# A change to a kernel

A Trainium2 kernel in raw Bass. Each change is traced through the code before it is run; then its result is given, and at the end why.

## The inputs

From the reference program:

~~~python
D_MODEL = 1024
BATCH = 1
SEQ = 512
DEPTH = 2
CHUNK = 64
N_META = 16
EPS = 1e-6
GLA_HEADS = 4
GLA_DV = D_MODEL // 2 // GLA_HEADS
GLA_DK = GLA_DV // 2
GLA_LOWRANK = 16
GLA_TAU = 16.0
FOX_DH = 64
FOX_HEADS = D_MODEL // 2 // FOX_DH
Q_BLOCK = 128
FORGET_BIAS_INIT = 4.0
D_FF = 128 * (-(-8 * D_MODEL // (3 * 128)))
CONV_W = 3
GLA_WIDTH = GLA_HEADS * GLA_DV
FOX_WIDTH = FOX_HEADS * FOX_DH
MIX_WIDTH = GLA_WIDTH + FOX_WIDTH
IN_SIZES = (GLA_HEADS * GLA_DK, GLA_HEADS * GLA_DK, GLA_WIDTH, GLA_WIDTH, GLA_LOWRANK,
            FOX_WIDTH, FOX_WIDTH, FOX_WIDTH, FOX_HEADS)
N_IN = sum(IN_SIZES)
DEPTH_2 = 1
N_HEADS = 8
HEAD_DIM = 128
ATTN_WIDTH = N_HEADS * HEAD_DIM
N_IDX_HEADS = 8
IDX_DIM = 64
TOPK_MAX = 256
CONV_WIDTH = D_MODEL
CONV_K = 3
D_FF_2 = ((8 * D_MODEL // 3 + 255) // 256) * 256
IDX_SCALE = (N_IDX_HEADS ** -0.5) * (IDX_DIM ** -0.5)
PROJ_WIDTH = int(sum(_PROJ_SIZES))
PROJ_SPLITS = [int(s) for s in np.cumsum(_PROJ_SIZES)[:-1]]
def setup_inputs(seed=0):
    out = dict(first_inputs(seed))
    for name, value in second_inputs(seed + 1).items():
        if name != "x":
            out[name + "_2"] = value
    return out
def setup_inputs(seed=0):
    import zlib
    import numpy as np
    out = dict(_drawn_inputs(seed))
    spreads = {}
    factors = {'gla_norm': 3.904, 'norm_mix_g_2': 2.725, 'norm_ffn_g_2': 11.273, 'norm_final_g_2': 8.027}
    for name, (base, spread) in spreads.items():
        noise = np.random.default_rng([zlib.crc32(name.encode()), seed]).standard_normal(out[name].shape)
        drawn = base * np.exp(spread * noise) if base else spread * noise
        out[name] = __import__('jax').numpy.asarray(drawn.astype(out[name].dtype))
    for name, factor in factors.items():
        out[name] = (out[name] * factor).astype(out[name].dtype)
    return out
~~~

## The kernel

This version passes the check below. Parts that the changes do not touch are left out, as marked.

~~~python
from collections import deque
from contextlib import ExitStack
from itertools import zip_longest
import numpy as np
import concourse.bass as bass
from concourse import mybir
F32 = mybir.dt.float32
F32R = mybir.dt.float32r
BF16 = mybir.dt.bfloat16
ALU = mybir.AluOpType
ACT = mybir.ActivationFunctionType
AX = mybir.AxisListType
# ... lines 13 to 20 left out
FULL = [(0, 0, 264), (1, 264, 264)]
# ... lines 22 to 25 left out
NW = 2
WMAX = 11 * 128
QSCALE = 128 ** -0.5
IDX_SCALE = (8 ** -0.5) * (64 ** -0.5)
# ... lines 30 to 44 stand in the diff
        if n + 2 < len(pairs):
            nx = pairs[n + 1]
            out += [(jj, 6), (nx, 1), (jj, 7), (nx, 2), (nx, 5), (jj, 3), (jj, 4)]
        elif n + 2 == len(pairs):
            nx = pairs[n + 1]
            out += [(jj, 6), (nx, 1), (jj, 7), (nx, 2), (nx, 5), (jj, 3), (nx, 6), (jj, 4), (nx, 7), (nx, 3), (nx, 4)]
    return out
def tiles():
    out = []
    def fm(role, name, layer, c0, nk=8, k0=0, cols=128):
        out.append(((name, layer, k0, nk, [(c0, cols)]), role))
    def tm(role, name, layer, c0, cols):
        step = 1024 // cols
        for k in range(0, 8, step):
            out.append(((name, layer, k, step, [(c0, cols)]), role + (k // step,)))
    def gated(f, half, u, g, pair, extra):
        name, layer, c0 = u
        plain = SEVEN[f] * (1 - half) if f in SEVEN else 11
        for jj in range(plain):
            fm(pair + (half, jj) + extra[0], name, layer, c0 + 128 * (11 * half + jj))
            fm(extra[2] + (half, jj) + extra[1], g[0], g[1], g[2] + 128 * (11 * half + jj))
        for jj, p in by_seven(plain):
            of, k0 = {1: (u, 0), 2: (u, 4), 5: (g, 0), 6: (g, 4), 7: (g, 0), 4: (u, 4), 3: (g, 4)}[p]
            fm(("seven", f, half, jj, p), of[0], of[1], of[2] + 128 * (11 * half + jj), nk=4, k0=k0)
# ... lines 69 to 91 left out
        for half in range(2):
# ... lines 93 to 118 left out
    for half in range(2):
# ... lines 120 to 126 left out
def vec_plan():
    cols, at = [], 0
# ... lines 129 to 133 left out
    for l in range(2):
        add(("attn", l), "attn_norm", (l,), 1024)
        add(("ffn", l), "ffn_norm", (l,), 1024)
# ... lines 137 to 146 left out
    add("ffn2", "norm_ffn_g_2", (0,), 1024)
    add("final2", "norm_final_g_2", (), 1024)
    return cols, at
PLAN = tiles()
ROLE = [role for _, role in PLAN]
SIZE = [nk * sum(n for _, n in cols) for (_, _, _, nk, cols), _ in PLAN]
WIDE = [sum(n for _, n in cols) for (_, _, _, _, cols), _ in PLAN]
AT = {role: i for i, role in enumerate(ROLE)}
# ... lines 155 to 157 left out
def parts_of(role):
    if role[0] in REALS or role[:2] == ("down", 1):
        return REAL
    if role[:2] == ("up", 1):
# ... lines 162 to 178 stand in the diff
        place[i] = at
        size = 512 if role[0] == "seven" else WMAX
# ... lines 181 to 188 stand in the diff
    for i, role in enumerate(ROLE):
        if role[0] == "seven":
            if n % NR != NR - 1:
                n += NR - 1 - n % NR
            at[i], size, ring[i] = 512 * k, 512, SMALL[k]
            k = (k + 1) % 11
        else:
            at[i], size, ring[i] = WMAX * (n % NR), WMAX, n % NR
            n += 1
        times[ring[i]] = times.get(ring[i], 0) + 1
        count[i] = times[ring[i]]
        before[i] = max(last[at[i]:at[i] + size])
        last[at[i]:at[i] + size] = [i] * size
    return at, before, ring, count
def weight_places():
    entries, at, sums_at, made, ready, size, sums = [], {}, {}, [], {}, 0, 0
    for i, (entry, role) in enumerate(PLAN):
        if role[0] != "seven":
            at[i] = size
            entries.append(entry)
            size += 128 * SIZE[i]
        elif ROLE[i - 1][0] != "seven":
            f, half, first = role[1:4]
            pairs = range(first, 11)
            block = 65536 * len(pairs)
            blocks = {}
            for p in (1, 5, 2, 3):
                blocks[p] = size, False
                for jj in pairs:
                    entries.append(PLAN[AT["seven", f, half, jj, p]][0])
                    if p != 5:
                        at[AT["seven", f, half, jj, p]] = size
                    size += 65536
            own = blocks[5]
# ... lines 223 to 250 stand in the diff
        i = state["next"]
# ... lines 252 to 265 stand in the diff
            for pair in zip_longest(later, splits):
                todo.extend(x for x in pair if x)
        else:
            todo.extend(splits + later)
            drain()
        return i
    def drip():
        if todo:
            what = todo.popleft()
            step(*what)
            if what[0] == "rest" and what[2] == REST_PARTS.get(ROLE[what[1]][0], 1) - 1:
                after_rest(what[1])
    def drain():
        while todo:
            drip()
    def flush():
        drain()
        todo.extend(("rest", i, q) for i in rests for q in range(REST_PARTS.get(ROLE[i][0], 1)))
# ... lines 284 to 286 left out
        role = ROLE[i]
# ... lines 288 to 312 left out
    def fm(hook=None, at=1, hold=False, before={}, early=()):
        i = take()
        for what in early:
            drip()
            step(*what)
        if early:
            let_go()
        nk = PLAN[i][0][3]
        for k in range(nk):
            if hook and k == at:
                step(*hook)
            if k in before:
                step(*before[k])
            step("mm", i, k, k + 1)
            if k < nk - 1:
                yield
        held.append(i)
        if not hold:
            let_go()
        yield
    def tm(hook=None):
# ... lines 334 to 346 left out
    def run(fg, bg=(), rate=lambda: 1.0):
        due, back, alive = 0.0, iter(bg), True
        for _ in fg:
            drip()
            due += rate()
            while alive and due >= 1.0:
                due -= 1.0
                try:
                    if next(back) == "blocked":
# ... lines 356 to 359 left out
        for _ in back:
            pass
        state["spread"] = False
    pieces = deque()
    def seven():
        last = ()
        while ROLE[state["next"]][0] == "seven":
            i = state["next"]
            _, f, half, jj, p = ROLE[i]
            if ROLE[i - 1][0] != "seven":
# ... lines 370 to 378 stand in the diff
                last = deque(last_operands(f))
            if last:
                step(*last.popleft())
                step(*last.popleft())
            step("prod7", f, half, jj, p)
            step({1: "p1st", 2: "c11", 5: "p5th", 6: "u2nd", 7: "c22", 3: "c12", 4: "c21"}[p], f, half, jj)
            if p == 3 and f < 2:
                pieces.append(("conv7", f, half, jj, 1))
            if p == 4:
                pieces.extend([("conv7", f, half, jj, 0)] if f < 2 else [])
                pieces.extend(("%s7" % what, f, half, jj) for what in ("silu", "gate", "hidh", "hidl"))
            yield
        while pieces:
# ... lines 392 to 400 left out
    def short_split():
        assert ROLE[state["split"]][0] == "out"
        step("split", state["split"], 0, 1)
        state["split"] += 1
    def attention(l):
        step("zeros", l)
        state["spread"] = True
        whole = AT["whole", l, 6]
        late = []
        def fg():
            if l:
                first = take()
# ... lines 413 to 417 left out
            else:
                yield from fm(hold=True)
                first = take()
# ... lines 421 to 556 left out
        run(fg(), bg(), lambda: RATE_FOX if "out" in done else RATE_OUT if "state" in done else RATE_STATE)
        step("mixin", l, 7)
        for i in whole, whole + 1:
            step("mm", i, 7, 8)
            step("evac", i)
        ffn = "ffn", l
        for j in range(6):
            i = state["next"]
            state["next"] += 1
# ... lines 566 to 568 left out
            if j in (0, 2):
                step("split", state["split"], 0, 1)
                state["split"] += 1
            step("evac", i)
            if j:
                prep(ffn, j - 1)
        for j in range(5, 8):
            prep(ffn, j)
    def ffn_conv(l):
        step("pads", l)
        def fg():
            for half in range(2):
# ... lines 581 to 590 stand in the diff
                        step("meta2")
                    yield from seven()
                for _ in range(8):
                    yield from fm()
        run(fg())
    def index_and_conv():
        step("idxpads")
        state["spread"] = True
        def fg():
            yield from fm(hook=("rmsmid",), at=7, hold=True)
            yield from fm(early=[("midln",), ("midexp",)], before={4: ("rmsend",)})
            for j in range(1, 4):
                yield from fm(before={3: ("iw",)} if j == 2 else {})
            for _ in range(24):
                yield from fm()
            while "scored" not in done:
                yield
            step("rtok", ("mid",))
            yield from tm()
            yield from tm()
            for _ in range(16):
                yield from fm()
        base = state["next"]
        def bg():
            while ("qi", 3) not in done or state["next"] < base + 6:
# ... lines 616 to 629 left out
    def heads():
# ... lines 631 to 641 left out
        def bg():
            for s in range(34):
# ... lines 644 to 647 left out
                if s < 32:
                    if s % 4 == 0:
                        while ("dq", s // 4) not in done:
# ... lines 651 to 662 left out
        run(fg(), bg(), lambda: RATE_HEADS)
    def plain(n):
        def fg():
            for _ in range(n):
                yield from fm()
        run(fg())
    def ffn_gate():
        def fg():
            for half in range(2):
# ... lines 672 to 680 stand in the diff
                for _ in range(8 - half):
                    yield from fm()
        run(fg())
        final()
    def final():
# ... lines 686 to 688 left out
        step("last", 0)
# ... lines 690 to 695 left out
        step("last", 1)
# ... lines 697 to 701 left out
    for j in range(8):
        step("prep", ("attn", 0), j)
        if j in (0, 3):
            step("split", 0, j // 3, 2)
# ... lines 706 to 725 left out
        for _ in range(16):
# ... lines 727 to 732 left out
STEPS = schedule()
# ... lines 734 to 747 left out
SPLIT_DONE, HIGH_DONE, _n = {}, {}, 0
# ... lines 749 to 761 left out
def square_adds():
    n, out = 0, {}
    for s in STEPS:
# ... lines 765 to 768 left out
SQ_ADD = square_adds()
def banks():
    out, g = {}, 0
    for i, role in enumerate(ROLE):
        if role[0] == "seven":
            first = AT[role[:4] + (1,)]
            if i == first:
                out[i], g = g, 1 - g
            else:
                out[i] = out[first]
# ... lines 779 to 783 left out
        if role[0] not in TOKEN_MAJOR:
            g = 1 - g
    return out
BANK = banks()
FIRST = {"ffglr", "ki"}
SUMS_DVE = count_of(("c11", "c22", "c12"))
SUMS_ACT = count_of(("p1st", "p5th", "u2nd", "c21"))
SUMS_IN = count_of(("norm7", "sum7"))
def first_of_stage(role):
    return (role[0] == "ki" or (role[0] == "gq" and role[2] == 0) or role[:1] + role[2:] in (("part", 0), ("whole", 6))
            or (role[0] == "up" and role[2:] == (0, 0, 0)) or (role[0] in ("down", "d2") and role[-1] == 0)
            or (role[0] in ("yc", "ya", "mo") and role[1] == 0) or role == ("u2", 0, 0))
def fox_round(l, w, r):
    return 9 * (4 * l + w // 4) + 2 * (w % 4) + r
def fox_rounds(w):
    return 3 if w % 4 == 3 else 2
def nth7(f, half, jj):
    return 11 * (2 * f + half) + jj
def hid_tile(m, f, jj):
    if f == 2:
        return m.hid2H[:, jj, :], m.hid2L[:, jj, :], m.Gt[:, jj % 2, :]
    o = NM if f else 0
    return m.hidH[:, jj, o:L], m.hidL[:, jj, o:L], m.Av[:, 2 * (jj % 2) + 1, o:L]
def halves(ap):
    return ap.rearrange("p (a b) -> p a b", a=2)
def flat(ap):
    return ap.rearrange("p a b -> p (a b)")
def hid_nth(role):
    if role[0] in ("up", "down"):
        return (2 * role[1] + role[2]) * 11
# ... lines 814 to 820 left out
class Signals:
    def __init__(self, nc, ctx):
        def new(name):
            return ctx.enter_context(nc.semaphore(name))
        self.ring = [new(f"ring{i}") for i in range(NR + 7)]
# ... lines 826 to 829 left out
        self.chunk = new("chunk")
# ... lines 831 to 838 left out
        self.w_hi, self.a_hi, self.square, self.rms = new("w_hi"), new("a_hi"), new("square"), new("rms")
# ... lines 840 to 847 left out
        self.conv0, self.gate, self.hid_hi = new("conv0"), new("gate"), new("hid_hi")
        self.sums_act, self.seven_hi = new("sums_act"), new("seven_hi")
# ... lines 850 to 853 left out
        self.w_lo, self.a_lo, self.sq_dve, self.dve = new("w_lo"), new("a_lo"), new("sq_dve"), new("dve")
# ... lines 855 to 858 left out
        self.last, self.sq_half = new("last"), new("sq_half")
        self.k_lo, self.q_lo = new("k_lo"), new("q_lo")
        self.la, self.kd, self.state, self.mix_gla, self.gated_mix = new("la"), new("kd"), new("state"), new("mix_gla"), new("gated_mix")
        self.fsum, self.f_max, self.f_norm, self.mix_fox = new("fsum"), new("f_max"), new("f_norm"), new("mix_fox")
        self.f_meta = new("f_meta")
        self.taps, self.gated, self.hid_lo = new("taps"), new("gated"), new("hid_lo")
# ... lines 865 to 868 left out
        self.final_pool, self.made = new("final_pool"), new("made")
        self.consts, self.pool, self.sel, self.meta_pool = new("consts"), new("pool"), new("sel"), new("meta_pool")
        self.kzero, self.idxzero, self.vzero = new("kzero"), new("idxzero"), new("vzero")
class Memory:
# ... lines 873 to 889 left out
        self.after = sb("after", [128, 128])
# ... lines 891 to 918 left out
            self.S = sb("S", [128, 9, 2, 128], F32, c)
# ... lines 920 to 944 left out
            self.Hs = sb("Hs", [128, 4, L + 2], F32, c)
# ... lines 946 to 960 left out
                sb("rest", [128, 8 * 512 + 4 * L - 5 * 1024], F32, c1)
# ... lines 962 to 1004 left out
        half, k = {1: (0, 0), 2: (0, 4), 8: (1, 0), 4: (1, 4)}[p]
# ... lines 1006 to 1008 left out
        n, at = STAGE[f][1], {5: 0, 6: 1, 7: 2, 3: 3}[p]
# ... lines 1010 to 1027 left out
    def psum(self, i, rows=slice(0, 128)):
        parts, g = parts_of(ROLE[i]), self.pair(i)
# ... lines 1030 to 1037 left out
def pe_program(nc, m, s):
# ... lines 1039 to 1042 left out
        if role[0] in ("part", "whole") and k < 4:
# ... lines 1044 to 1046 left out
        if role[0] in ("down",):
# ... lines 1048 to 1055 left out
    def wait_operand(role, k):
        if role[0] == "gq":
            e.wait_ge(s.a_lo, OPERAND["prep", ("attn", role[1]), k])
        elif role[0] == "part":
            e.wait_ge(s.a_lo, OPERAND["mixin", role[1], k])
        elif role[0] == "whole":
            if k >= 6:
                e.wait_ge(s.a_lo, OPERAND["mixin", role[1], k])
        elif role[0] == "up":
            e.wait_ge(s.a_lo, OPERAND["prep", ("ffn", role[1]), k])
        elif role[0] == "u2":
            e.wait_ge(s.a_lo, OPERAND["prep", ("ffn2",), k])
# ... lines 1068 to 1071 left out
        elif role[0] in ("down", "d2"):
            e.wait_ge(s.hid_lo, hid_nth(role) + k + 1)
        elif role[0] == "yc":
            e.wait_ge(s.z_lo, k + 1)
        elif role[0] == "mo":
# ... lines 1077 to 1084 stand in the diff
        if role[0] in ("down", "d2"):
            k0 = 0
        M = min(w, 128)
        wh = m.high(i)[:, 0:nk * w].rearrange("p (k n) -> p k n", n=w)
        wl = m.low(i)[:, 0:nk * w].rearrange("p (k n) -> p k n", n=w)
        if ka == 0:
# ... lines 1091 to 1096 left out
            if token_major[g]:
                n, first = token_major[g]
                e.wait_ge(s.tm_act, 2 * n - (1 if first else 0))
                e.wait_ge(s.tm_dve, 2 * n - (1 if first else 0))
                token_major[g] = None
            filled[g] = NTH["evac", i]
        for k in range(ka, kb):
# ... lines 1104 to 1107 left out
            kx = k - 2 if role[0] in ("part", "whole") and 2 <= k < 4 else k0 + k
            for c, (a, b) in enumerate(((wh, xh), (wh, xl), (wl, xh))):
# ... lines 1110 to 1112 left out
        if kb == nk:
            done.then_inc(s.chunk, 1)
    def prod7(f, half, jj, p):
# ... lines 1116 to 1136 left out
        e.wait_ge(s.w_lo, SPLIT_DONE[i][0])
# ... lines 1138 to 1144 left out
        done.then_inc(s.chunk, 1)
    def mmhalf(i, half, k):
        role, g = ROLE[i], BANK[i]
# ... lines 1148 to 1157 left out
        if k == 10:
            done.then_inc(s.chunk, 1)
# ... lines 1160 to 1163 left out
    def tm(i, j):
        role = ROLE[i]
        name, c, cols = role[0], role[-1], WIDE[i]
        nk = 1024 // cols
        n = TM_NTH[role[:-1]]
        out = token_major_bank(m, i, j)
        if c == 0:
            if j == 0:
# ... lines 1172 to 1175 left out
                elif name == "gk":
                    e.wait_ge(s.rms, RMS["rms", ("attn", role[1])])
# ... lines 1178 to 1191 left out
        for kk in range(nk):
# ... lines 1193 to 1195 left out
            if j == 0:
                if kk == 0:
                    e.wait_ge(s.ring[RING[i]], 16 * LOADED[i])
# ... lines 1199 to 1212 left out
        if j == 4:
            done.then_inc(s.chunk, 1)
        elif k == 7 and j:
            done.then_inc(s.tm_mm, 1)
    def ffp(l):
# ... lines 1218 to 1221 left out
        e.wait_ge(s.w_lo, SPLIT_DONE[i][-1])
# ... lines 1223 to 1232 left out
        done.then_inc(s.chunk, 1)
# ... lines 1234 to 1240 left out
    def rms(key):
# ... lines 1242 to 1253 left out
    def rtok(key):
        if key == ("mid",):
            e.wait_ge(s.relu, 32)
            e.wait_ge(s.rms, RMS["rmsmid",])
        else:
            e.wait_ge(s.rms, RMS["rms", key])
        for j, (t0, _) in enumerate(TOK):
# ... lines 1261 to 1349 left out
        for tq, lo, nk, at in pieces:
# ... lines 1351 to 1356 left out
        for at, mt in diagonal:
# ... lines 1358 to 1374 left out
        for q, (hh, at) in enumerate(tiles):
# ... lines 1376 to 1389 left out
        at = NM if i == 1 else 0
        tiles = [(0, 0, 0, NM, True, True)] * (i == 1)
        tiles += [(j, j + (i == 1), at, 128, j == 0, j == i) for j in range(i + 1)]
        for q, (j, t, at, nq, first, last) in enumerate(tiles):
# ... lines 1394 to 1412 left out
    def iscore(i, h):
# ... lines 1414 to 1423 left out
        parts = [(0, 0, end)] if end <= 512 else FULL
# ... lines 1425 to 1441 left out
    def ds(n):
# ... lines 1443 to 1450 left out
        parts = [(0, 0, end)] if end <= 512 else FULL
# ... lines 1452 to 1472 left out
    for _ in range(WARM):
# ... lines 1474 to 1476 left out
    parts = {"mm": mm, "prod7": prod7, "ffp": ffp, "ffsel": ffsel, "mmhalf": mmhalf, "rmshalf": rmshalf, "tm": tm, "rms": rms, "rmsmid": rmsmid, "rtok": rtok, "gz": gz, "gb": gb, "gdec": gdec, "gst": gst,
             "go": go, "gn": gn, "ft": ft, "fs": fs, "fo": fo, "nsum": nsum, "iw": iw, "is": iscore, "dt": dt, "ds": ds,
             "do": do}
    for kind, *args in STEPS:
        if kind in parts:
            parts[kind](*args)
def act_program(nc, m, s, XT):
# ... lines 1484 to 1487 left out
    BLOCKS = ((0,), (1, 2), (3, 4))
    def lnexp():
        if table["set"] != "lnexp":
# ... lines 1491 to 1500 stand in the diff
            elif i not in PLACE:
                e.wait_ge(s.fo, 32 * (ROLE[i][1] + 1))
        e.activation(m.high(i)[:, c], m.raw(i)[:, c], ACT.Copy).then_inc(s.w_hi, 1)
    def operand_high(out, h, g):
        e.activation(out, h, ACT.Copy, scale=g).then_inc(s.a_hi, 1)
    def prep(key, j):
# ... lines 1507 to 1512 left out
        elif key[0] == "ffn":
            e.wait_ge(s.psum, NTH["evac", AT["out" if j < 6 else "whole", key[1], j]])
            if j >= 6:
                e.wait_ge(s.chunk, AT["out", key[1], 5] + 1)
        elif key == ("ffn2",):
            e.wait_ge(s.psum, NTH["evac", AT["mo", j]])
        t0 = NM if key == ("ffn2",) else 0
        operand_high(m.aH[:, j, t0:L], m.hT[:, j, t0:L], m.vc(key if len(key) == 2 else "ffn2", j))
    def sq(key, j):
        t0 = NM if key in (("ffn2",), ("final",)) else 0
# ... lines 1523 to 1542 left out
    def ffc(l):
        i = AT["ffglr", l]
        e.wait_ge(s.chunk, i + 1)
        e.activation(halves(m.osq[:, :]), m.pair(i)[:, :, 0:264], ACT.Copy).then_inc(s.ffc, 1)
    def rms(key):
# ... lines 1548 to 1550 left out
        e.wait_ge(s.rms_mm, RMS["rms", key])
# ... lines 1552 to 1554 left out
        e.activation(out, out, ACT.Exp, scale=-0.5).then_inc(s.rms, 1)
    def last(half):
# ... lines 1557 to 1559 left out
        e.wait_ge(s.last, half + 1)
# ... lines 1561 to 1596 left out
    def midexp():
        e.wait_ge(s.mid, 2)
        e.activation(m.rbc[:, :], m.rbc[:, :], ACT.Exp, scale=-0.5).then_inc(s.rms, 1)
# ... lines 1600 to 1602 left out
    def tmout(i, j):
        if j % 2:
            return
        role, w = ROLE[i], WIDE[i]
# ... lines 1607 to 1618 left out
        if j == 4:
            e.wait_ge(s.chunk, i + 1)
# ... lines 1621 to 1624 left out
    def rest(i, q):
        role = ROLE[i]
# ... lines 1627 to 1653 left out
        elif role[0] == "up":
            _, l, half, jj, which = role
# ... lines 1656 to 1661 left out
            e.activation(av, m.Hs[:, slot, 2 + o:L + 2], ACT.Identity, scale=m.vc(("cw", l, 2), col),
                         bias=m.vc(("cb", l), col)).then_inc(s.conv0, 1)
            if which:
                table["set"] = "other"
                e.wait_ge(s.taps, 2 * n + 2)
                e.activation(av, av, ACT.Silu).then_inc(s.gate, 1)
                if half and jj == 0:
                    e.wait_ge(s.chunk, AT["down", l, 0, 7] + 1)
# ... lines 1670 to 1709 left out
        elif role[0] == "g2":
            _, half, jj = role
# ... lines 1712 to 1715 left out
            if half and jj == 0:
                e.wait_ge(s.chunk, AT["d2", 0, 7] + 1)
            e.wait_ge(s.gated, n + 1)
            e.activation(m.hid2H[:, jj, :], m.Gt[:, b, :], ACT.Copy).then_inc(s.hid_hi, 1)
    def high7(f, p):
        e.wait_ge(s.seven_in, SUMS_IN["norm7", f, 7] if p in (1, 2, 4) else SUMS_IN["sum7", f, p])
        if p in (7, 3, 4):
            e.wait_ge(s.chunk, AT["seven", f, 0, SEVEN[f], 1])
        e.activation(m.seven_operand(f, p)[0], m.seven_source(f, p), ACT.Copy).then_inc(s.seven_hi, 1)
    def p1st(f, half, jj):
        i, n, nth = AT["seven", f, half, jj, 1], STAGE[f][1], nth7(f, half, jj)
        e.wait_ge(s.chunk, i + 1)
        if f == 2:
            if nth >= 2:
                e.wait_ge(s.gated, nth - 1)
        elif nth >= 2:
            e.wait_ge(s.taps, 2 * nth - 2)
        e.activation(m.pair_out(f, jj, 0)[:, 0:n], m.G[BANK[i]][:, 0, 0:n], ACT.Copy).then_inc(s.sums_act, 1)
    def p5th(f, half, jj):
        i, n, nth = AT["seven", f, half, jj, 5], STAGE[f][1], nth7(f, half, jj)
        e.wait_ge(s.chunk, i + 1)
        if f == 2 and nth >= 2:
            e.wait_ge(s.hid_lo, nth - 1)
        e.activation(m.pair_out(f, jj, 1)[:, n:2 * n], m.G[BANK[i]][:, 1, 0:n], ACT.Copy).then_inc(s.sums_act, 1)
    def u2nd(f, half, jj):
        i, n = AT["seven", f, half, jj, 6], STAGE[f][1]
        e.wait_ge(s.chunk, i + 1)
        e.activation(m.pair_out(f, jj, 1)[:, 0:n], m.G[BANK[i]][:, 0, 0:n], ACT.Copy).then_inc(s.sums_act, 1)
    def c21(f, half, jj):
        i, n = AT["seven", f, half, jj, 4], STAGE[f][1]
        e.wait_ge(s.chunk, i + 1)
        e.activation(m.pair_out(f, jj, 0)[:, n:2 * n], m.G[BANK[i]][:, 0, 0:n], ACT.Copy).then_inc(s.sums_act, 1)
    def conv7(f, half, jj, which):
        n, col, slot = nth7(f, half, jj), 11 * half + jj + NFF * which, 2 * (jj % 2) + which
        o = NM if f else 0
        if which:
# ... lines 1752 to 1757 left out
        e.activation(m.Av[:, slot, o:L], m.Hs[:, slot, 2 + o:L + 2], ACT.Identity, scale=m.vc(("cw", f, 2), col),
                     bias=m.vc(("cb", f), col)).then_inc(s.conv0, 1)
    def silu7(f, half, jj):
        table["set"] = "other"
        if f == 2:
            e.wait_ge(s.sums_dve, SUMS_DVE["c12", f, half, jj])
            e.activation(m.Gt[:, jj % 2, :], m.Gt[:, jj % 2, :], ACT.Silu, scale=-1.0).then_inc(s.gate, 1)
            return
        n = nth7(f, half, jj)
        av = m.Av[:, 2 * (jj % 2) + 1, NM if f else 0:L]
        e.wait_ge(s.taps, 2 * n + 1)
        e.activation(av, av, ACT.Silu).then_inc(s.gate, 1)
    def hidh7(f, half, jj):
        high, low, product = hid_tile(m, f, jj)
        if half and jj == 0:
            e.wait_ge(s.chunk, AT[("d2", 0, 7) if f == 2 else ("down", f, 0, 7)] + 1)
        e.wait_ge(s.gated, nth7(f, half, jj) + 1)
        e.activation(high, product, ACT.Copy).then_inc(s.hid_hi, 1)
    def evac(i):
        role = ROLE[i]
# ... lines 1778 to 1783 left out
    def mixin(l, k):
# ... lines 1785 to 1792 left out
        if k == 4:
            e.wait_ge(s.chunk, AT["fq", l, 3] + 1)
        operand_high(mix_tile(m, k)[0], m.mixT[:, k, :], 1.0)
    def attin(h):
# ... lines 1797 to 1799 left out
        if h == 2:
            e.wait_ge(s.chunk, AT["ga", 7] + 1)
# ... lines 1802 to 1920 left out
    parts = {"high7": high7, "p1st": p1st, "p5th": p5th, "u2nd": u2nd, "c21": c21, "conv7": conv7, "silu7": silu7, "hidh7": hidh7, "split": split, "prep": prep, "xm": xm, "gains": gains, "ffc": ffc, "sq": sq, "rms": rms, "prepmid": prepmid, "last": last, "rmshalf": rmshalf, "rmsmid": rmsmid, "rmsend": rmsend, "midln": midln, "midexp": midexp,
             "tmout": tmout, "rest": rest, "evac": evac, "mixin": mixin, "attin": attin, "gz": gz, "gb": gb, "gdec": gdec,
             "go": go, "gn": gn, "fsum": fsum, "ft": ft, "fs": fs, "fo": fo, "nsq": nsq, "nsum": nsum, "is": iscore, "dt": dt,
             "ds": ds, "do": do}
# ... lines 1925 to 1930 stand in the diff
    return high[:, kx, :], low[:, kx, :]
def token_major_out(m, role, j):
    if role[0] == "vv":
        return m.vv[:, j, 512 * role[1]:512 * role[1] + 512]
# ... lines 1935 to 1940 left out
    return m.G[BANK[i] if j < 3 else 1 - BANK[i]][:, (j - 1) % 2, :]
def dve_program(nc, m, s):
    e = nc.vector
    X = m.X
# ... lines 1945 to 1951 stand in the diff
            if l:
                e.wait_ge(s.chunk, AT["ffglr", 0] + 1)
            else:
                e.wait_ge(s.inputs, 32)
            gain = m.vc(("attn", l), 0, 8).rearrange("p (k n) -> p k n", n=1).broadcast_to([128, 8, 32])
            e.tensor_tensor(m.wg[:, :, :], m.raw(i)[:, 0:256].rearrange("p (k n) -> p k n", n=32), gain,
                            ALU.mult).then_inc(s.w_lo, 1)
            return
        e.wait_ge(s.w_hi, HIGH_DONE[i][q])
        e.tensor_tensor(m.low(i)[:, c], m.raw(i)[:, c], m.high(i)[:, c].bitcast(F32), ALU.subtract).then_inc(s.w_lo, 1)
    def gains():
        e.wait_ge(s.vecs, 16)
        e.tensor_tensor(m.gains[:, :], m.vc("final", 0, 8), m.vc("mix2", 0, 8), ALU.mult).then_inc(*own.one())
        for f in range(2):
            for t in range(3 if f in SEVEN else 0):
                w = m.vc(("cw", f, t), NFF + SEVEN[f], NFF - SEVEN[f])
# ... lines 1968 to 1972 left out
    def prep(key, j):
        if key == ("attn", 0) and j == 0:
            e.wait_ge(s.inputs, 32)
        t0 = NM if key == ("ffn2",) else 0
# ... lines 1977 to 2014 left out
    def add(key, j):
        squares = m.squares if key[0] == "ffn" else m.mixT
        to, by = ((0, 1), (2, 3), (4, 5), (6, 7), (0, 2), (4, 6), (0, 4))[j - 1]
        first = SQ_ADD[key, 1]
        if j < 5:
            e.wait_ge(s.square, max(NTH["sq", key, 0], NTH["sq", key, 2 * j - 1]))
        else:
            e.wait_ge(s.sq_dve, first - 1 + (2, 4, 6)[j - 5])
# ... lines 2023 to 2040 left out
    def tmout(i, j):
        role, n, w = ROLE[i], TM_NTH[ROLE[i][:-1]], WIDE[i]
        if j == 0:
# ... lines 2044 to 2048 left out
            first = 2 if w == 512 else 1
# ... lines 2050 to 2064 left out
    def scaled(i, out, rows=slice(0, 128), by=None):
        parts = parts_of(ROLE[i])
# ... lines 2067 to 2071 left out
    def evac(i):
        role = ROLE[i]
        if role[0] != "ffglr":
            e.wait_ge(s.chunk, i + 1)
        else:
            l = role[1]
            e.wait_ge(s.ffsum, l + 1)
            e.wait_ge(s.rms, RMS["rms", ("attn", l)])
            e.wait_ge(s.kzero, l + 1)
            scaled(i, m.ffT[:, :], slice(0, 8)).then_inc(*own.one())
            scaled(i, m.glrT[32:48, :], slice(32, 48)).then_inc(s.psum, 1)
        if role[0] == "gq":
            if role[2] == 0:
                e.wait_ge(s.rms, RMS["rms", ("attn", role[1])])
# ... lines 2086 to 2097 left out
        elif role[0] in ("part", "whole", "out", "down", "mo", "d2"):
            parts = parts_of(role)
            h = split_view(m.hT[:, role[-1], parts[0][1]:L], parts)
            e.tensor_tensor(h, m.psum(i), h, ALU.add).then_inc(s.psum, 1)
        elif role[0] == "up":
            _, l, half, jj, which = role
            if role[2:] == (0, 0, 0):
                e.wait_ge(s.rms, RMS["rms", ("ffn", l)])
            scaled(i, m.Hs[:, 2 * (jj % 2) + which, 2 + parts_of(role)[0][1]:L + 2]).then_inc(s.psum, 1)
        elif role[0] == "ki":
            e.wait_ge(s.rms, RMS["rmsmid",])
            scaled(i, m.tmpn[0:72, 2, :], slice(0, 72)).then_inc(s.psum, 1)
# ... lines 2110 to 2139 left out
        elif role[0] == "u2":
            if role[1:] == (0, 0):
                e.wait_ge(s.rms, RMS["rms", ("ffn2",)])
# ... lines 2143 to 2145 left out
    def rest(i, q):
        role = ROLE[i]
# ... lines 2148 to 2168 left out
        elif role[0] == "up":
            _, l, half, jj, which = role
# ... lines 2171 to 2173 left out
            e.wait_ge(s.conv0, 2 * n + which + 1)
# ... lines 2175 to 2177 left out
            e.scalar_tensor_tensor(out=av, in0=m.Hs[:, slot, o:L], scalar=m.vc(("cw", l, 0), col), in1=av,
                                   op0=ALU.mult, op1=ALU.add).then_inc(s.taps, 1)
# ... lines 2180 to 2237 left out
        elif role[0] == "g2":
            _, half, jj = role
# ... lines 2240 to 2245 left out
    def norm7(f, j):
        t, n = STAGE[f]
        out = m.seven_normed[f // 2][:, 2 * n * j:2 * n * j + 2 * n]
        e.wait_ge(s.rms, RMS["rms", ("ffn2",) if f == 2 else ("ffn", f)])
        e.scalar_tensor_tensor(out=out, in0=m.hT[:, j, t:L], scalar=m.vc("ffn2" if f == 2 else ("ffn", f), j), in1=m.rbc[:, t:L],
                               op0=ALU.mult, op1=ALU.mult).then_inc(s.seven_in, 1)
# ... lines 2252 to 2268 left out
    def c11(f, half, jj):
        i, n = AT["seven", f, half, jj, 2], STAGE[f][1]
        out = m.pair_out(f, jj, 0)[:, 0:n]
        e.wait_ge(s.sums_act, SUMS_ACT["p1st", f, half, jj])
        e.wait_ge(s.chunk, i + 1)
        e.tensor_tensor(out, out, X[:, 2 + BANK[i], 0:n], ALU.add).then_inc(s.sums_dve, 1)
    def c22(f, half, jj):
        i, n = AT["seven", f, half, jj, 7], STAGE[f][1]
        out = m.pair_out(f, jj, 1)[:, n:2 * n]
        e.wait_ge(s.sums_act, SUMS_ACT["p5th", f, half, jj])
        e.wait_ge(s.chunk, i + 1)
        e.tensor_tensor(out, out, m.G[BANK[i]][:, 0, 0:n], ALU.add).then_inc(s.sums_dve, 1)
    def c12(f, half, jj):
        i, n = AT["seven", f, half, jj, 3], STAGE[f][1]
        out = m.pair_out(f, jj, 1)[:, 0:n]
        e.wait_ge(s.sums_act, SUMS_ACT["u2nd", f, half, jj])
        e.wait_ge(s.chunk, i + 1)
        e.tensor_tensor(out, out, m.G[BANK[i]][:, 1, 0:n], ALU.add).then_inc(s.sums_dve, 1)
    def conv7(f, half, jj, which):
        n, col, slot = nth7(f, half, jj), 11 * half + jj + NFF * which, 2 * (jj % 2) + which
        o = NM if f else 0
        av = m.Av[:, slot, o:L]
        e.wait_ge(s.conv0, 2 * n + 2 - which)
        e.scalar_tensor_tensor(out=av, in0=m.Hs[:, slot, 1 + o:1 + L], scalar=m.vc(("cw", f, 1), col), in1=av,
                               op0=ALU.mult, op1=ALU.add).then_inc(*own.one())
        e.wait_ge(own.sem, own.n)
        e.scalar_tensor_tensor(out=av, in0=m.Hs[:, slot, o:L], scalar=m.vc(("cw", f, 0), col), in1=av,
                               op0=ALU.mult, op1=ALU.add).then_inc(s.taps, 1)
    def gate7(f, half, jj):
        n, product = nth7(f, half, jj), hid_tile(m, f, jj)[2]
        u = m.U[:, jj % 2, :] if f == 2 else m.Av[:, 2 * (jj % 2), NM if f else 0:L]
        e.wait_ge(s.gate, n + 1)
        if f == 2:
            e.wait_ge(s.sums_act, SUMS_ACT["c21", f, half, jj])
        else:
            e.wait_ge(s.taps, 2 * n + 2)
        e.tensor_tensor(product, product, u, ALU.mult).then_inc(s.gated, 1)
    def hidl7(f, half, jj):
        high, low, product = hid_tile(m, f, jj)
        e.wait_ge(s.hid_hi, nth7(f, half, jj) + 1)
        e.tensor_tensor(low, product, high.bitcast(F32), ALU.subtract).then_inc(s.hid_lo, 1)
    def normed(j):
        if j == 0:
# ... lines 2312 to 2314 left out
    def last(half):
        i = len(PLAN) - 1
        c = slice(NM + 256 * half, NM + 256 * half + 256)
        e.wait_ge(s.chunk, i + 1 + half)
        e.tensor_tensor(m.hT[:, 7, c], m.G[BANK[i]][:, half, 0:256], m.hT[:, 7, c], ALU.add).then_inc(s.last, 1)
# ... lines 2320 to 2323 left out
    def store(half, j):
        c = slice(NM + 256 * half, NM + 256 * half + 256)
# ... lines 2326 to 2331 left out
    def pads(l):
        e.wait_ge(s.chunk, AT["out", l, 5] + 1)
# ... lines 2334 to 2501 left out
    parts = {"norm7": norm7, "sum7": sum7, "low7": low7, "c11": c11, "c22": c22, "c12": c12, "conv7": conv7, "gate7": gate7,
# ... lines 2503 to 2509 left out
def pool_program(nc, m, s, CS, W, SU):
    e = nc.gpsimd
    own = Tally(s.pool)
    before = [own.sem, 0]
    def ordered():
        if before[1]:
            e.wait_ge(before[0], before[1])
    def constant(t, first, base=None, value=None, op=None):
        ordered()
        e.memset(t, first).then_inc(*own.one())
        before[:] = [own.sem, own.n]
        if op is not None:
# ... lines 2522 to 2524 left out
            before[:] = [own.sem, own.n]
# ... lines 2526 to 2533 left out
    def store(half, j):
# ... lines 2535 to 2540 left out
        before[:] = [own.sem, own.n]
# ... lines 2542 to 2546 left out
    def zeros(l):
        if l:
            e.wait_ge(s.chunk, AT["down", l - 1, 1, 7] + 1)
# ... lines 2550 to 2553 left out
    def make(n):
        to, size, (at, of_sums), add = MADE[n]
        out = SU[to:to + size].rearrange("(p n) -> p n", p=128)
        block = (SU if of_sums else W)[at:at + size].rearrange("(p n) -> p n", p=128)
        if n:
            e.wait_ge(s.made, 16 * n)
        if add:
            e.dma_start(out, block, accum_op=ALU.add, max_dma_last_dim=8192).then_inc(s.made, 16)
        else:
            e.dma_start(out, block).then_inc(s.made, 16)
# ... lines 2564 to 2567 left out
    def sums(l, h):
# ... lines 2569 to 2576 left out
    def idxpads():
        e.wait_ge(s.chunk, AT["down", 1, 1, 7] + 1)
# ... lines 2579 to 2612 left out
    before[:] = [own.sem, own.n]
    for t in range(4):
        for c, n, row in (0, 8, 0), (32, 16, 8):
# ... lines 2616 to 2621 left out
            else:
                done.then_inc(*own.one())
                before[:] = [own.sem, own.n]
    parts = {"make": make, "xm": xm, "store": store, "zeros": zeros, "fsum": fsum, "sums": sums, "idxpads": idxpads, "rtok": rtok}
# ... lines 2626 to 2628 left out
def sp_program(nc, m, s, W, XT, MT, VE, WAU, OUT, SU):
    e = nc.sync
    def load(i):
        was = RAWWAS[i]
        if was >= 0:
            e.wait_ge(s.w_lo, SPLIT_DONE[was][-1])
            if was in TM_CHUNK:
                e.wait_ge(s.tm_raw, 4 * TM_CHUNK[was])
        if i in READY:
            e.wait_ge(s.made, 16 * READY[i])
        src = (SU if i in READY else W)[WEIGHT_AT[i]:WEIGHT_AT[i] + 128 * SIZE[i]]
        e.dma_start(m.raw(i), src.rearrange("(p n) -> p n", p=128)).then_inc(s.ring[RING[i]], 16)
    def split(i, q, parts):
# ... lines 2642 to 2644 left out
    def meta2():
        e.wait_ge(s.seven_in, SUMS_IN["norm7", 1, 7])
        e.wait_ge(s.a_lo, OPERAND["prep", ("ffn", 1), 7])
        e.wait_ge(s.square, NTH["sq", ("ffn", 1), 7])
# ... lines 2649 to 2667 left out
    parts = {"split": split, "meta2": meta2, "store": store}
# ... lines 2669 to 2672 left out
def program(nc, W, XT, MT, VE, WAU, CS, OUT):
    vec_plan()
    with ExitStack() as ctx:
        s = Signals(nc, ctx)
        m = Memory(nc, ctx, VE.shape[1])
        SU = nc.dram_tensor("weight_sums", (SUMS_SIZE,), F32, kind="Internal").ap()
# ... lines 2679 to 2683 left out
def packed_weights(inputs):
    parts = []
    for name, layer, k0, nk, cols in chunk_plan():
# ... lines 2687 to 2689 left out
        at = 0
# ... lines 2691 to 2699 left out
    at = 0
# ... lines 2701 to 2718 left out
def kernel(**inputs):
# ... lines 2720 to 2726 left out
    sums = nc.dram_tensor("sums", (2, 8, L), F32, kind="Internal").ap()
# ... lines 2728 to 2730 left out
~~~

## The check

Each version is built for the chip and then run in the instruction-level simulator with its race detector on. The run must end, and the outputs must be finite and agree with the reference within bounds. A version can fail by a data race, a semaphore race, a deadlock, NaN or inf, wrong values, a read of memory that it has not written, or a refusal by the build. The simulator fills memory that was never written with NaN and refuses most reads of bytes that still belong to an earlier tile.

## Change 1, to the kernel above

~~~diff
--- before.py
+++ after.py
@@ -30,15 +30,18 @@
 TOPK = 132
 GATES = 3
 WARM = 16
-SEVEN = {0: 4, 1: 4, 2: 3}
+SEVEN = {0: 4, 1: 4, 2: 4}
 STAGE = {0: (0, 264), 1: (12, 258), 2: (16, 256)}
 SMALL = (0, 4, 5, 1, 6, 7, 2, 8, 9, 3, 10)
 SUMS = (5, (1, 5)), (6, (5, 3)), (4, (6, 2)), (7, (5, 3))
-EVERY = 3.5, 5
+EVERY, SOON = (0.85, 1.2), 64
 RATE_STATE, RATE_OUT, RATE_FOX, RATE_INDEX, RATE_HEADS = 0.5, 0.75, 0.8, 0.33, 0.62
 LNEXP = "natural_log_exp_and_others"
 def by_seven(first):
     out, pairs = [], list(range(first, 11))
+    if 0 < first < 11:
+        out = [(jj, p) for jj in pairs[:2] for p in (1, 2, 5)] + [(jj, p) for p in (6, 7, 3, 4) for jj in pairs[:2]]
+        pairs = pairs[2:]
     if pairs:
         out += [(pairs[0], 1), (pairs[0], 2), (pairs[0], 5)]
     for n, jj in enumerate(pairs):
@@ -162,17 +165,19 @@
         return TAPS
     return PARTS.get(role[0], FULL)
 def places():
-    place, was, n = {}, {}, 0
+    place, was, early, n, first, run = {}, {}, {}, 0, 0, 0
     last, k = [-1] * (NW * WMAX), 0
     for i, role in enumerate(ROLE):
         if role[0] in ("out", "ffglr"):
             continue
         if role[0] == "seven":
             if ROLE[i - 1][0] != "seven":
-                run = 1
+                first, run = i, 1
                 while ROLE[i + run][0] == "seven":
                     run += 1
-                k = -run % 5
+                k = 0 if n % 2 == 0 else 3
+            elif i - first == run // 2:
+                k = -(run - run // 2) % 5
             at, k, n = 512 * k, (k + 1) % 5, n + n % 2
         else:
             at, n = WMAX * (n % NW), n + 1
@@ -181,8 +186,10 @@
         before = max(last[at:at + size])
         if before >= 0:
             was[i] = before
+        if ROLE[i - 1][0] == "seven" and role[0] != "seven":
+            early[i] = max(last[at:at + 1024])
         last[at:at + size] = [i] * size
-    return place, was
+    return place, was, early
 def raw_places():
     at, before, ring, count, n, k = {}, {}, {}, {}, 0, 0
     last, times = [-1] * (NR * WMAX), {}
@@ -223,28 +230,41 @@
             for p, (base, more) in SUMS:
                 base = own if p == 7 else blocks[base]
                 more = own if p == 5 else blocks[more]
-                made.append((sums, block, base, False))
-                made.append((sums, block, more, True))
+                for of, add in (base, False), (more, True):
+                    for q in range(4):
+                        made.append((sums + q * block // 4, block // 4, (of[0] + q * block // 4, of[1]), add))
                 blocks[p] = sums, True
                 for jj in pairs:
                     c = AT["seven", f, half, jj, p]
                     at[c], ready[c] = sums, len(made)
                     sums += 65536
     return entries, at, made, ready, sums
-PLACE, WAS = places()
+PLACE, WAS, EARLY = places()
 RAWAT, RAWWAS, RING, LOADED = raw_places()
 ENTRIES, WEIGHT_AT, MADE, READY, SUMS_SIZE = weight_places()
 def schedule():
     steps = []
-    state = {"split": 0, "next": 0, "spread": False, "made": 0, "work": 0}
+    state = {"split": 0, "next": 0, "spread": False, "made": 0, "work": 0, "piece": 0}
     rests, held, todo = [], [], deque()
     done = set()
     def step(*what):
         steps.append(what)
+    def splits_at(i):
+        out = []
+        while state["split"] < len(PLAN):
+            c, q = state["split"], state["piece"]
+            if ROLE[c][0] == "out" or (EARLY[c] if c in EARLY and q == 0 else WAS.get(c, -1)) >= i:
+                break
+            n = 2 if c in EARLY or state["spread"] and SIZE[c] >= 768 else 1
+            out.append(("split", c, q, n))
+            state["piece"] = (q + 1) % n
+            state["split"] += state["piece"] == 0
+        return out
     def background(i):
         n = state["made"]
         state["work"] += 0.25 if ROLE[i][0] == "seven" else 1
-        if n < len(MADE) and state["work"] >= (2 + EVERY[0] * n if n < 16 else 2 + EVERY[0] * 16 + EVERY[1] * (n - 16)):
+        if (n < len(MADE) and state["work"] >= 2 + EVERY[0] * min(n, SOON) + EVERY[1] * max(n - SOON, 0)
+                and ROLE[i][0] not in ("part", "whole")):
             step("make", n)
             state["made"] += 1
     def take():
@@ -252,14 +272,7 @@
         state["next"] += 1
         background(i)
         drain()
-        splits = []
-        while state["split"] < len(PLAN):
-            c = state["split"]
-            if ROLE[c][0] == "out" or WAS.get(c, -1) >= i:
-                break
-            n = 2 if state["spread"] and SIZE[c] >= 768 else 1
-            splits += [("split", c, q, n) for q in range(n)]
-            state["split"] += 1
+        splits = splits_at(i)
         later = [("rest", i, q) for i in rests for q in range(REST_PARTS.get(ROLE[i][0], 1))]
         rests.clear()
         if state["spread"]:
@@ -370,9 +383,8 @@
                 flush()
             state["next"] += 1
             background(i)
-            while state["split"] < len(PLAN) and WAS.get(state["split"], -1) < i and ROLE[state["split"]][0] != "out":
-                step("split", state["split"], 0, 1)
-                state["split"] += 1
+            for what in splits_at(i):
+                step(*what)
             if pieces:
                 step(*pieces.popleft())
             if half == 0 and ROLE[i - 1][0] != "seven":
@@ -581,10 +593,10 @@
                 made = operands(l) if l in SEVEN and not half else []
                 for jj in range(11 if l not in SEVEN else SEVEN[l] * (1 - half)):
                     first = half + jj == 0
-                    now, made = ([], made) if first else (made[:8], made[8:])
+                    now, made = ([], made) if first else (made[:7], made[7:])
                     yield from fm(hold=first, before={k: ("add", ("ffn", l), k) for k in range(1, 8)} if first else
                                   dict(enumerate(now[0:4], 2)))
-                    yield from fm(hook=("rms", ("ffn", l)) if first else None, at=5, before=dict(enumerate(now[4:8], 2)))
+                    yield from fm(hook=("rms", ("ffn", l)) if first else None, at=5, before=dict(enumerate(now[4:7], 3)))
                 assert not made
                 if l in SEVEN:
                     if l and not half:
@@ -672,9 +684,9 @@
                 made = operands(2) if 2 in SEVEN and not half else []
                 for jj in range(11 if 2 not in SEVEN else SEVEN[2] * (1 - half)):
                     first = half + jj == 0
-                    now, made = ([], made) if first else (made[:16], made[16:])
-                    yield from fm(hold=first, before=dict(enumerate(now[0:8])))
-                    yield from fm(hook=("rms", ("ffn2",)) if first else None, before=dict(enumerate(now[8:16])))
+                    now, made = ([], made) if first else (made[:7], made[7:])
+                    yield from fm(hold=first, before=dict(enumerate(now[0:4], 2)))
+                    yield from fm(hook=("rms", ("ffn2",)) if first else None, before=dict(enumerate(now[4:7], 3)))
                 assert not made
                 if 2 in SEVEN:
                     yield from seven()
@@ -1077,8 +1089,8 @@
             e.wait_ge(s.m_lo, k + 1)
     def wait_weights(i, k):
         nk, n = PLAN[i][0][3], len(SPLIT_DONE[i])
-        if k % (nk // n if n > 1 else nk) == 0:
-            e.wait_ge(s.w_lo, SPLIT_DONE[i][k * n // nk])
+        if k == 0 or n == 2 and k == (8 if i in EARLY else nk // 2):
+            e.wait_ge(s.w_lo, SPLIT_DONE[i][k > 0])
     def mm(i, ka, kb):
         role, g, parts = ROLE[i], BANK[i], parts_of(ROLE[i])
         nk, k0, w = PLAN[i][0][3], PLAN[i][0][2], WIDE[i]
@@ -1491,10 +1503,14 @@
             e.preload_act_table_set(LNEXP)
             table["set"] = "lnexp"
     def split(i, q, parts):
-        c = slice(q * SIZE[i] // parts, (q + 1) * SIZE[i] // parts)
+        c = piece(i, q, parts)
         if ROLE[i][0] == "ffglr":
             return
-        if q == 0:
+        if i in EARLY:
+            e.wait_ge(s.chunk, (WAS if q else EARLY)[i] + 1)
+            if q == 0:
+                e.wait_ge(s.ring[RING[i]], 16 * LOADED[i])
+        elif q == 0:
             e.wait_ge(s.ring[RING[i]], 16 * LOADED[i])
             if i in WAS:
                 e.wait_ge(s.chunk, WAS[i] + 1)
@@ -1925,6 +1941,10 @@
     for kind, *args in STEPS:
         if kind in parts:
             parts[kind](*args)
+def piece(i, q, parts):
+    if i in EARLY:
+        return slice(1024, SIZE[i]) if q else slice(0, 1024)
+    return slice(q * SIZE[i] // parts, (q + 1) * SIZE[i] // parts)
 def mix_tile(m, k):
     high, low = (m.mixH, m.mixL) if k < 2 else (m.mixH2, m.mixL2) if k < 4 else (m.aH, m.aL)
     kx = k - 2 if 2 <= k < 4 else k
@@ -1945,7 +1965,7 @@
     own = Tally(s.dve)
     BLOCKS = ((0,), (1, 2), (3, 4))
     def split(i, q, parts):
-        c = slice(q * SIZE[i] // parts, (q + 1) * SIZE[i] // parts)
+        c = piece(i, q, parts)
         if ROLE[i][0] == "ffglr":
             l = ROLE[i][1]
             e.wait_ge(s.ring[RING[i]], 16 * LOADED[i])
~~~

### Trace

1. The hunks in diff order.
- Constants: `SEVEN[2]` goes from 3 to 4. `EVERY` becomes `(0.85, 1.2)` with `SOON = 64`.
- `by_seven`: for `0 < first < 11`, the first two pairs are interleaved product by product.
- `places`: start slots of seven runs change, and an `early` table is added.
- `weight_places`: every weight-sum DMA becomes four quarter DMAs.
- `schedule`: `splits_at` and `state["piece"]` replace two loops, and `background` skips part and whole.
- `ffn_conv` and `ffn_gate`: operand preparation goes in groups of 7.
- `wait_weights`, both `split` functions and a new `piece`: a tile in EARLY is cut at element 1024.

2. The new product order. Half 0 of stage f = 0 has `first = SEVEN[0] = 4`, so `pairs = 4..10` and the new branch runs. It gives (4,1),(4,2),(4,5),(5,1),(5,2),(5,5),(4,6),(5,6),(4,7),(5,7),(4,3),(5,3),(4,4),(5,4), and then pair 6 starts with (6,1),(6,2),(6,5). Half 1 has `plain = 0`, so it keeps the older order.

3. Do two interleaved pairs share PSUM? `banks()` toggles `g` only when `i == first`, at product 1 of a pair, and the other products take `out[first]`. Pair 4 and pair 5 lie in opposite groups, and pair 6 returns to pair 4's group after (4,4). Inside each pair the order 1,2,5,6,7,3,4 is unchanged. The bank assignment closes; pair 6's fill waits are in lines left out of `prod7`.

4. The sums semaphores. `c12`, `c22` and `c11` wait for `SUMS_ACT[...]`, which comes from `count_of` over STEPS by key. These follow the new order, so their waits still name the right producers.

5. The convolution pieces' `conv0` and `taps` waits do not use such a table. `seven()` pops one piece at the start of a chunk and appends after the product. The trips are:
- (4,3): appends conv7(4,1).
- (5,3): pops conv7(4,1), appends conv7(5,1).
- (4,4): pops conv7(5,1), appends conv7(4,0), silu7, gate7, hidh7, hidl7 of pair 4.
- (5,4): pops conv7(4,0), appends pair 5's conv7(5,0) and its tail.
- (6,1): pops silu7(4).
- (6,2): pops gate7(4).

So the convolutions run in the order (4,1), (5,1), (4,0), where the earlier order put (4,1), (4,0) together.

6. Semaphore values. `nth7(0, 0, 4) = 4`, so 4 pairs are done before and conv0 and taps both stand at 8. ScalarE raises conv0: (4,1) to 9, (5,1) to 10, (4,0) to 11.
- VectorE conv7(4,1) waits `2*4+2-1 = 9`, and its last instruction raises taps to 9.
- conv7(5,1) waits `2*5+1 = 11`, met once ScalarE has done (4,0); taps goes to 10.
- conv7(4,0) waits 10, already covered by the 11 before it; taps goes to 11.

Does the wait for 11 form a cycle? ScalarE's conv7(4,0) comes after c21(4), which needs chunk (4,4). The splits for that product stand earlier in STEPS than VectorE's conv7(5,1). Nothing printed makes ScalarE's (4,0) wait on VectorE work behind (5,1). No cycle shows.

7. gate7(4): `e.wait_ge(s.gate, n + 1)` and `e.wait_ge(s.taps, 2 * n + 2)`, the latter 10. It reads `u = m.Av[:, 2*(jj%2), ...]`, slot 0, which conv7(4,0) writes with the instruction that raises taps to 11. The value 10 is now conv7(5,1)'s, on slot 3. Does `s.gate >= 5` cover it? silu7(4) waits `taps >= 2*4+1 = 9`, which is conv7(4,1). It does not wait for 11 either. So the read of Av slot 0 has no wait on its producer. Both are VectorE instructions, yet the Trainium skill's VectorE page says that the DRAIN does not make a same-engine read after a write safe. The code's own `own.sem` wait between the two taps instructions shows the same need. An intervening split might separate them in time, but its semaphores order other data.

8. A cross-engine place with the same count. `p1st(0, 0, 6)` has nth = 6 and waits `taps >= 2*6-2 = 10`. It writes `m.pair_out(f, jj, 0)[:, 0:n]`. conv7 which = 0 becomes available only after product 4 finishes pair_out 0, and jj 4 and 6 share parity, so this is the Hs slot 0 storage (the body of `pair_out` is left out, the pieces' timing implies it). VectorE conv7(4,0) reads `m.Hs[:, 0, ...]` twice and signals 11. At taps = 10 it may not have started its reads. ScalarE's other predecessors, silu7(4) at taps 9 and chunk (6,1), do not wait for those reads. This is a write against a read on two engines with nothing between.

9. Stage 2. There gate7 waits `SUMS_ACT["c21", ...]` and silu7 waits `SUMS_DVE["c12", ...]`, keyed by name, and no conv7 is appended. Raising SEVEN[2] to 4 leaves this path consistent, with the assertions on `made` checked at build time.

10. EARLY pieces. The tile after a seven run is `down` or `d2` with nk = 11, 1408 elements. Piece 0 is 0:1024, eight k blocks, and piece 1 the remaining three. `wait_weights` waits at k = 0 and k = 8, which agrees. ScalarE waits `EARLY+1` for piece 0 and `WAS+1` for piece 1. `splits_at` tests the same two. This closes.

11. Weight sums. Quarter sizes are 16384 times the pair count, divisible by 128. Each quarter accumulate follows its copy with `made >= 16*n` on one queue, and `ready` is `len(made)`, past all quarters. This closes. Pace: 6 groups of 32 DMAs give 192; the last needs work about 209, beside about 218 for 48 DMAs at the older pace, so the new pace ends no later apart from the part and whole skips.

12. Weighing. The positional counts `2*n+2` and `2*nth-2` assume that a pair's two convolutions are adjacent, and the new order breaks this in stages 0 and 1. The missing order exists on every schedule and is met first in stage 0, at pair 4's gate and pair 6's first evacuation. Wrong values would be only a consequence. The forecast is a data race reported by the detector.

Verdict before the run: it fails with a data race (chance of passing: 4 in 100).

### Result

The version failed with a data race.

~~~text
RaceCondition: Single-core race (core 0)
WRITE(Hs) without proper synchronization with prior op READ(Hs) which is DVE instruction #482, but this WRITE is only synchronized with DVE instructions through #480.
Prior Instruction I-22674 : DVE TensorScalarPtr wait:S[conv0]>=10 out=[dt.float32@Av_set:[[2112, 128], [1, 528]]] in=[dt.float32@Hs_set+1:[[2120, 128], [1, 528]], dt.float32@vec_set+72:[[458, 128], [1, 1]], dt.float32@Av_set:[[2112, 128], [1, 528]]] op0=AluOpType.mult reverse0=False op1=AluOpType.add reverse1=False apply_transpose=False is_tensor_scalar_addr=False is_scalar_tensor_tensor=True is_tensor_tensor_scan=False negate_second_output=False  update:S[dve]++1
Current Instruction I-17873 : ACT Activation wait:S[taps]>=10 out=[dt.float32@Hs_set+2:[[2120, 128], [1, 264]]] in=[dt.float32@G0_set:[[1024, 128], [1, 264]], 0, 1, 0] func=ActivationFunctionType.Copy  update:S[sums_act]++1
~~~

## Trying a fix

Step 8 found it: DVE #482, reading `Hs` under `conv0>=10`, is `conv7(4,0)`; ACT's write is `p1st` of pair 6, whose `taps>=10` covers only through #480. Step 7's `gate7` count slips alike. Counts must follow the convolutions' actual places in `STEPS`.

~~~diff
--- before.py
+++ after.py
@@ -812,4 +812,9 @@
 def nth7(f, half, jj):
     return 11 * (2 * f + half) + jj
+def conv_nth(n, which):
+    order = [(nth7(*s[1:4]), s[4]) for s in STEPS if s[0] == "conv7"]
+    if (n, which) not in order:
+        return 2 * n + 2
+    return 2 * sum(SEVEN[f] for f in range(n // 22 + 1)) + order.index((n, which)) + 1
 def hid_tile(m, f, jj):
     if f == 2:
@@ -1746,5 +1751,5 @@
                 e.wait_ge(s.gated, nth - 1)
         elif nth >= 2:
-            e.wait_ge(s.taps, 2 * nth - 2)
+            e.wait_ge(s.taps, conv_nth(nth - 2, 0))
         e.activation(m.pair_out(f, jj, 0)[:, 0:n], m.G[BANK[i]][:, 0, 0:n], ACT.Copy).then_inc(s.sums_act, 1)
     def p5th(f, half, jj):
@@ -1782,5 +1787,5 @@
         n = nth7(f, half, jj)
         av = m.Av[:, 2 * (jj % 2) + 1, NM if f else 0:L]
-        e.wait_ge(s.taps, 2 * n + 1)
+        e.wait_ge(s.taps, conv_nth(n, 1))
         e.activation(av, av, ACT.Silu).then_inc(s.gate, 1)
     def hidh7(f, half, jj):
@@ -2309,5 +2314,5 @@
         o = NM if f else 0
         av = m.Av[:, slot, o:L]
-        e.wait_ge(s.conv0, 2 * n + 2 - which)
+        e.wait_ge(s.conv0, conv_nth(n, which))
         e.scalar_tensor_tensor(out=av, in0=m.Hs[:, slot, 1 + o:1 + L], scalar=m.vc(("cw", f, 1), col), in1=av,
                                op0=ALU.mult, op1=ALU.add).then_inc(*own.one())
@@ -2322,5 +2327,5 @@
             e.wait_ge(s.sums_act, SUMS_ACT["c21", f, half, jj])
         else:
-            e.wait_ge(s.taps, 2 * n + 2)
+            e.wait_ge(s.taps, conv_nth(n, 0))
         e.tensor_tensor(product, product, u, ALU.mult).then_inc(s.gated, 1)
     def hidl7(f, half, jj):
~~~

Stage 0 now counts 9, 10, 11, 12 for (4,1), (5,1), (4,0), (5,0), so `p1st` of pair 6 and `gate7` of pair 4 wait for 11. Each counted convolution stands no later in `STEPS` than its waiter, so no cycle should arise. Stage 1 adds 16 for the plain pairs of both stages. The main risk is another fault in stage 2, the EARLY pieces or left-out waits of `prod7`; a pass is more likely than not. Chance of passing: 73 in 100.

The patched version passed the check.

The pass bears out the miscounted wait. The patch cures it: `p1st` and `gate7` now wait for the increment of the convolution they depend on, and the interleaving stays whole. The `silu7` and `conv0` waits were not at fault: for pair 5's `silu7` and `conv7(5,1)` they fall from 11 to 10, and VectorE's `conv7(4,0)`, whose old wait for 10 was covered by the wait for 11 before it, now waits for 11 itself. No hunk was tested alone, so `gate7`'s need is unproven by run; the patched version was not run on a chip.

## Why change 1 failed

A wait for a count protects only work behind the increments that make up that count, in the order in which they are raised. Before the change each pair's two increments of `taps` were adjacent, so a closed formula named the right one. The Trainium skill's architecture overview says engines run in parallel and synchronise only through semaphores. A chip could therefore overwrite Hs before it is read; not run.

The trace in hindsight. The forecast was right. Step 8 decided it, and steps 5 and 6 supplied the order; their counts hold.

Step 11 is false in "about 218 for 48 DMAs at the older pace": the last has n = 47, giving 2 + 3.5*16 + 5*31 = 213. Its conclusion survives, since the new last start is 208.8.

Step 8 inferred `pair_out`'s storage from left-out lines; the message confirms `Hs_set+2`. Step 10 took nk = 11 for the tile after a seven run, which the printed lines only suggest.

Step 7's gate7 gap was not reported. The patched version closes it, waiting `conv_nth(n, 0)`, 11 for pair 4. The runs leave open whether the checker would have objected there.

To carry over. When a change interleaves work whose waits use closed formulas such as `2 * nth - 2`, list the increments in their new order and check which instruction raises each awaited value, including waits that free a buffer for reuse.
